# A change to a kernel

A Trainium2 kernel in raw Bass. Each change is traced through the code before it is run; then its result is given, and at the end why.

## The inputs

From the reference program:

~~~python
D_MODEL = 2048
BATCH = 1
SEQ = 256
DEPTH = 1
HEAD_DIM = 128
A_Q_HEADS = 8
A_KV_HEADS = 2
A_GROUP = A_Q_HEADS // A_KV_HEADS
A_HALF_WINDOW = 128
B_PATTERNS = ((128, 1), (512, 4), (2048, 16))
B_GROUPS = 3
B_HEADS_PER_GROUP = 4
B_HEADS = B_GROUPS * B_HEADS_PER_GROUP
B_HALF_SPAN = 64
N_BUCKETS = 32
MAX_DISTANCE = 1024
N_ATTN_HEADS = A_Q_HEADS + B_HEADS
PEER_HEADS = 8
PEER_NKEYS = 128
PEER_EXPERTS = PEER_NKEYS * PEER_NKEYS
PEER_QDIM = 256
PEER_TOPK = 16
PEER_TOKEN_BLOCK = 128
EPS = 1e-6
A_Q_W = A_Q_HEADS * HEAD_DIM
A_KV_W = A_KV_HEADS * HEAD_DIM
B_W = B_HEADS * HEAD_DIM
B_OUT_W = B_HEADS_PER_GROUP * HEAD_DIM
IN_WIDTH = A_Q_W + 2 * A_KV_W + 3 * B_W + 2 * D_MODEL
kernel_name = "hybrid_gated_swa_dilated_peer"
_drawn_inputs = setup_inputs
def setup_inputs(seed: int = 0) -> dict:
    key = jax.random.key(seed)
    ks = jax.random.split(key, 16)
    f32 = jnp.float32
    nrm = lambda k, shape, scale: jax.random.normal(k, shape, f32) * scale
    return {
        "x": nrm(ks[0], (BATCH, SEQ, D_MODEL), 1.0),
        "rel_bias": nrm(ks[1], (N_BUCKETS, N_ATTN_HEADS), 0.5),
        "norm_mix_g": 1.0 + nrm(ks[2], (DEPTH, D_MODEL), 0.01),
        "w_in": nrm(ks[3], (DEPTH, D_MODEL, IN_WIDTH), D_MODEL ** -0.5),
        "sink_a": nrm(ks[4], (DEPTH, A_Q_HEADS), 0.5),
        "w_oa": nrm(ks[5], (DEPTH, A_Q_W, D_MODEL), A_Q_W ** -0.5),
        "w_ob": nrm(ks[6], (DEPTH, B_OUT_W, D_MODEL), B_OUT_W ** -0.5),
        "w_out": nrm(ks[7], (DEPTH, D_MODEL, D_MODEL), D_MODEL ** -0.5),
        "norm_ffn_g": 1.0 + nrm(ks[8], (DEPTH, D_MODEL), 0.01),
        "peer_wq": nrm(ks[9], (DEPTH, D_MODEL, PEER_HEADS * PEER_QDIM), D_MODEL ** -0.5),
        "peer_keys": nrm(ks[10], (DEPTH, PEER_HEADS, 2, PEER_NKEYS, PEER_QDIM // 2), (PEER_QDIM // 2) ** -0.5),
        "peer_u": nrm(ks[11], (DEPTH, PEER_EXPERTS, D_MODEL), D_MODEL ** -0.5),
        "peer_v": nrm(ks[12], (DEPTH, PEER_EXPERTS, D_MODEL), PEER_HEADS ** -0.5),
        "norm_final_g": 1.0 + nrm(ks[13], (D_MODEL,), 0.01),
    }
def setup_inputs(seed=0):
    import zlib
    import numpy as np
    out = dict(_drawn_inputs(seed))
    spreads = {}
    factors = {'norm_mix_g': 6.396, 'sink_a': 8.0, 'norm_ffn_g': 22.984, 'norm_final_g': 30.776}
    for name, (base, spread) in spreads.items():
        noise = np.random.default_rng([zlib.crc32(name.encode()), seed]).standard_normal(out[name].shape)
        drawn = base * np.exp(spread * noise) if base else spread * noise
        out[name] = __import__('jax').numpy.asarray(drawn.astype(out[name].dtype))
    for name, factor in factors.items():
        out[name] = (out[name] * factor).astype(out[name].dtype)
    return out
~~~

## The kernel

This version passes the check below. Parts that the changes do not touch are left out, as marked.

~~~python
from contextlib import ExitStack
import numpy as np
import concourse.bass as bass
from concourse import mybir
F32 = mybir.dt.float32
F32R = mybir.dt.float32r
BF16 = mybir.dt.bfloat16
U32 = mybir.dt.uint32
ALU = mybir.AluOpType
ACT = mybir.ActivationFunctionType
AX = mybir.AxisListType
P = 128
T = 256
TT = T // P
D = 2048
KT = D // P
# ... lines 17 to 25 left out
PH, NK, TOPK = 8, 128, 16
# ... lines 27 to 31 left out
RAW, LOS = 4, 2
BODY = 4
N_QK, N_V, N_GATE = A_Q + B_H + A_KV + B_H, A_KV + B_H, 2 * KT
CHUNKS = {"qk": 2 * N_QK, "v": 2 * N_V, "gate": 2 * N_GATE, "o": KT + KT // 2,
          "out": 2 * KT, "pq": 2 * HC, "u": 2 * NK, "down": 2 * NK}
BLOCKS = {"qk": N_QK, "v": N_V, "gate": N_GATE, "o": KT, "out": KT, "pq": HC, "u": NK}
CHUNK0, BLOCK0 = {}, {}
_c = _b = 0
for _n in CHUNKS:
    CHUNK0[_n], BLOCK0[_n] = _c, _b
# ... lines 42 to 67 left out
    for g in range(B_G):
        kinds[1 + g, A_Q + g * B_S:A_Q + (g + 1) * B_S] = 1.0
    return kinds
UR = TT * PH + 1
U0 = UR + 2
# ... lines 73 to 78 stand in the diff
O_ORDER = [("a", 0), ("b", 0), ("a", 1)]
for _n in range(1, KT // 2):
    O_ORDER += [("b", _n), ("a", 2 * _n), ("a", 2 * _n + 1)]
O_DONE = [()] * len(O_ORDER)
for _c, (_kind, _n) in enumerate(O_ORDER):
# ... lines 84 to 89 left out
class Steps:
    def __init__(self, eng, sem):
        self.eng, self.sem, self.base, self.n, self.it, self.per, self.first = eng, sem, 0, 0, None, 0, 0
    def loop(self, it, per, first=0):
        self.it, self.per, self.first, self.n = it, per, first, 0
# ... lines 95 to 97 left out
        self.it, self.n = None, 0
    def did(self, ins):
        ins.then_inc(self.sem, 1)
        self.n += 1
        return ins
# ... lines 103 to 118 left out
    for it in range(1, peel):
# ... lines 120 to 140 left out
def build(nc, A, out):
    with ExitStack() as ctx:
        def sem(name):
            return ctx.enter_context(nc.semaphore(name))
        total = nc.sbuf_bytes_remaining // 32 * 32 - 32
        ctx.enter_context(nc.sbuf_tensor("slab", [P, total], mybir.dt.uint8))
# ... lines 147 to 152 left out
        def at(name, off, shape, dt=F32):
            return nc.alloc_sbuf_tensor_at(name, shape, dt, offset=off)
        raw = [at(f"raw{i}", RING + i * 4 * KB, [P, CW]) for i in range(RAW)]
        hi = [at(f"hi{i}", RING + (4 + i) * 4 * KB, [P, CW], F32R) for i in range(RAW)]
# ... lines 157 to 165 left out
        upper = [small(f"upper{i}", [P, T]) for i in range(2)]
        ident_at = misc[0]
        ident = small("ident", [P, P])
        ones = small("ones", [P, P])
        iota128 = small("iota128", [P, P])
# ... lines 171 to 174 left out
        stat = small("stat", [P, 8])
        group_max = small("group_max", [P, TT, B_G])
        one_at = misc[0]
        gate_t = small("gate_t", [P, T])
        rstd_in = nc.alloc_sbuf_tensor_at("rstd_in", [P, T], F32, offset=one_at)
# ... lines 180 to 185 stand in the diff
        v_nat = at("v_nat", ARENA + 34 * KB, [P, TT, N_V, HD])
        gates = at("gates", ARENA + 48 * KB, [P, 2 * KT, T])
        bias = at("bias", ARENA + 80 * KB, [P, HEADS, N_BIAS])
        prob = at("prob", ARENA + 110 * KB, [P, 2, B_G, T])
        prob_t = at("prob_t", ARENA + 116 * KB, [P, B_G, TT, T])
# ... lines 191 to 210 left out
        keys_sb = at("keys_sb", ARENA + 80 * KB, [P, HC, NK])
# ... lines 212 to 236 left out
        ps = [ctx.enter_context(nc.psum_tensor(f"ps{i}", [P, 512], F32)) for i in range(8)]
# ... lines 238 to 241 left out
        raw_landed = [sem(f"raw_landed{i}") for i in range(RAW)]
        hi_ready = sem("hi_ready")
        lo_ready = sem("lo_ready")
        chunk_used = sem("chunk_used")
        upper_ready = sem("upper_ready")
        block_summed = sem("block_summed")
# ... lines 248 to 269 left out
        x1_turned, x1_copied, x1_out = sem("x1_turned"), sem("x1_copied"), sem("x1_out")
        key_scores, score_ready, top_ready, top_kept = (
            sem("key_scores"), sem("score_ready"), sem("top_ready"), sem("top_kept"))
        best_ready, soft_ready, found_ready = sem("best_ready"), sem("soft_ready"), sem("found_ready")
# ... lines 274 to 282 stand in the diff
            sem("x2_in"), sem("g_final_in"), sem("x2_ready"), sem("x2_sq"), sem("y_ready"), sem("y_out"))
        block = ctx.enter_context(nc.Block())
        def flat(ap):
            return ap.rearrange("p a t -> p (a t)")
        def pick1(t, i):
            return flat(t[:, bass.ds(i, 1), :])
        @block.sync
        def _(sp):
            def load(name, it, s, first=False):
                c = CHUNK0[name] + BODY * it + s
                if not first:
                    sp.wait_ge(lo_ready, c - RAW + 1)
                src = A["w_" + name][bass.ds(BODY * it + s, 1), :, :].rearrange("a p n -> p (a n)")
                sp.dma_start(raw[s][:], src).then_inc(raw_landed[s], 16)
# ... lines 297 to 351 left out
            sp.dma_start(x1_dram.ap(), x1_nat[:].rearrange("p a d -> p (a d)")).then_inc(x1_out, 16)
# ... lines 353 to 357 left out
            sp.wait_ge(x1_out, 16)
# ... lines 359 to 374 left out
        def _(pool):
            pool.wait_ge(rescaled, 1)
            pool.wait_ge(block_summed, BLOCK0["v"] + 2)
            with pool.Fori(0, A_Q) as h:
                pool.wait_ge(scores_done, h + 1)
                nc.gpsimd.tensor_copy(q_now[:, 0, :], pick1(qk, h)).then_inc(q_staged, 1)
            with pool.Fori(0, B_S) as s:
                pool.wait_ge(scores_done, s + A_Q + 1)
                heads = qk[:, A_Q:A_Q + B_H, :].rearrange("p (g s) t -> p g s t", s=B_S)
                nc.gpsimd.tensor_copy(q_now[:], heads[:, :, bass.ds(s, 1), :].rearrange("p g a t -> p g (a t)")
# ... lines 385 to 387 left out
                for tt in range(TT):
                    vs = v_nat[:, tt, A_KV:, :].rearrange("p (g s) d -> p g s d", s=B_S)
                    nc.gpsimd.tensor_copy(v_now[:, tt, :, :], vs[:, :, bass.ds(s, 1), :].rearrange("p g a d -> p g (a d)")
                                          ).then_inc(v_staged, 1)
            pool.wait_ge(x1_ready, KT)
            nc.gpsimd.iota(iota16[:], [[1, TOPK]], base=0, channel_multiplier=0,
                           allow_small_or_imprecise_dtypes=True).then_inc(iota_ready, 1)
            pool.wait_ge(rstd_done, 1)
            for q in range(4):
                part = slice(4 * q, 4 * q + 4)
# ... lines 398 to 427 stand in the diff
                slot = s % RAW
                a.wait_ge(raw_landed[slot], it * 16 + (cb // 4 + s // 4) * 16 + 16)
                a.wait_ge(chunk_used, it * BODY + cb + s + 1)
                nc.scalar.copy(hi[slot][:], raw[slot][:]).then_inc(hi_ready, 1)
            def upper_of(b, e, used, multiplied_to=None):
                a.wait_ge(chunk_used, used + RAW)
                if multiplied_to is not None:
                    a.wait_ge(multiplied, multiplied_to)
                a.wait_ge(block_summed, b + 1)
                nc.scalar.copy(upper[e][:], ps[e][:, T:2 * T]).then_inc(upper_ready, 1)
            def body(name, it, after=None, used_by=None):
                c0, b0 = CHUNK0[name], BLOCK0[name]
                for s in range(BODY):
                    hi_of(c0, it, s + 2)
                    if name == "pq":
                        if s % 2:
                            n, e = it * 2 + s // 2, s // 2
                            a.wait_ge(chunk_used, it * BODY + c0 + s + 1 + RAW)
                            a.wait_ge(key_scores, n + 1)
                            nc.scalar.copy(query[e][:], ps[e][:, 0:T]).then_inc(block_summed, 1)
                    elif s % 2:
                        upper_of(it * 2 + b0 + s // 2, s // 2, it * BODY + c0 + s + 1,
                                 it * 2 + s // 2 - J_KEPT + 1 if used_by else None)
                    if after:
                        after(it, s)
            for ring in (vn_ready, score_ready, top_kept):
                a.sem_inc(ring, 2)
            a.sem_inc(o_ready, 1)
# ... lines 456 to 468 left out
            def line_and_root(it, s):
                if s == 1:
                    a.wait_ge(line_sum, 1)
                    nc.scalar.copy(line_sb[:], ps[6][0:HEADS, :]).then_inc(line_ready, 1)
# ... lines 473 to 479 left out
            def keep_v(it, s):
                if s % 2:
                    n, e = it * 2 + s // 2, s // 2 % 2
                    a.wait_ge(vt_turned, n + 3)
                    nc.scalar.copy(v_nat[:, :, bass.ds(n, 1), :].rearrange("p t a d -> p t (a d)"),
                                   ps[6 + e][:, 0:T].rearrange("p (t d) -> p t d", t=TT)).then_inc(vn_ready, 1)
            left = run(a, body, "v", (keep_v, 3), carry=True)
            def heads_a(h, s):
# ... lines 488 to 494 left out
                if s == 2:
                    a.wait_ge(prob_turned, h + 2)
                    nc.scalar.copy(prob_t[:, 0, :, :], ps[3][:].rearrange("p (k q) -> p k q", k=TT)).then_inc(prob_copied, 1)
                if s == 3:
                    a.wait_ge(pv_done, h + 1)
                    nc.scalar.copy(pick1(qk, h), ps[5][:, 0:T]).then_inc(o_ready, 1)
# ... lines 501 to 503 left out
            def slot(s4, last=False):
                def heads_b(half):
                    def f(it, s):
                        if last and half == 1 and s < 3:
# ... lines 508 to 510 left out
                            nc.scalar.copy(att[:, lo_:hi_, 0:T], qk[:, lo_:hi_, :]).then_inc(att_hi, 1)
# ... lines 512 to 521 left out
                        if half == 1 and s == 3:
                            a.wait_ge(pv_done, s4 + A_Q + 1)
                            nc.scalar.copy(pick1(qk, s4 + A_Q), ps[5][:, 0:T]).then_inc(o_ready, 1)
# ... lines 525 to 532 left out
            nc.scalar.copy(att[:, A_Q + B_S - 1, 0:T], qk[:, A_Q + B_S - 1, :]).then_inc(att_hi, 1)
            def sigmoid_of(n):
                a.wait_ge(block_summed, BLOCK0["gate"] + KT + n + 3)
                both = gates[:].rearrange("p (k n) t -> p k n t", k=2)[:, :, n, :]
                nc.scalar.activation(both, both, ACT.Sigmoid).then_inc(sig_ready, 1)
            def keep_merged(c):
                for n in O_DONE[c]:
                    a.wait_ge(merged_ready, n + 1)
                    nc.scalar.copy(move[:, n, 0:T], merged[n % 4][:]).then_inc(merged_hi, 1)
# ... lines 542 to 553 left out
            def keep_raw(it, s):
                if s % 2:
                    n = it * 2 + s // 2
                    a.wait_ge(x1_ready, n + 1)
                    nc.scalar.activation(move2[:, bass.ds(n, 1), 0:T].rearrange("p a t -> p (a t)"), pick1(x1, n), ACT.Copy,
                                         scale=g_ffn[:, bass.ds(n, 1)]).then_inc(raw_hi, 1)
            def square(it, s):
                if s % 2:
                    n = it * 2 + s // 2
                    a.wait_ge(sq_added, n + 1)
                    nc.scalar.activation(sq1[s // 2 % 2][:], pick1(x1, n), ACT.Square).then_inc(x1_sq, 1)
# ... lines 565 to 567 left out
            def root2(it, s):
# ... lines 569 to 573 left out
                if it == 2 and s == 2:
                    a.wait_ge(rstd_turned, 1)
                    nc.scalar.copy(rstd_tok[:], ps[5][:, 0:T].rearrange("p (t k) -> p t k", t=TT)[:, :, 0]).then_inc(rstd_kept, 1)
# ... lines 577 to 588 left out
            def keep_scores(it, s):
                if s % 2:
# ... lines 591 to 593 left out
                    nc.scalar.copy(score[e][:], ps[6 + e][:, 0:T].rearrange("p (t k) -> p t k", t=TT)).then_inc(score_ready, 1)
            def keep_top(it, s):
                if s % 2:
                    n, e = it * 2 + s // 2, s // 2 % 2
                    a.wait_ge(top_ready, n + 3)
                    nc.scalar.copy(top_s[:].rearrange("p t h c k -> p t (h c) k")[:, :, bass.ds(n, 1), :]
                                   .rearrange("p t a k -> p t (a k)"), top_now[e][:])
                    nc.scalar.copy(top_i[:].rearrange("p t h c k -> p t (h c) k")[:, :, bass.ds(n, 1), :]
                                   .rearrange("p t a k -> p t (a k)"), idx_now[e][:]).then_inc(top_kept, 1)
            left = run(a, body, "pq", (root2, 0), (keep_h2, 0), (turned, 3), (keep_scores, 3), (keep_top, 4),
                       carried=left, carry=True, peel=CHUNKS["pq"] // BODY)
            def gelu_of(j, e, dst):
                a.wait_ge(block_summed, j + BLOCK0["u"] + 3)
                nc.scalar.activation(dst, upper[e][:], ACT.Gelu).then_inc(act_ready, 1)
            def gelu_kept(it, s):
                if s == 0:
                    gelu_of(it * 2 - 1, 1, pick1(act, it * 2 - 1))
                if s == 2:
                    gelu_of(it * 2, 0, pick1(act, it * 2))
            a.wait_ge(x1_out, 16)
            body("u", 0, lambda it, s: (carried_out(left, s), gelu_kept(it, s) if s else None))
            with a.Fori(1, UR) as it:
                body("u", it, gelu_kept)
            a.wait_ge(best_ready, UR)
            for tt in range(TT):
                nc.scalar.activation(found_g[:, tt, :], found_g[:, tt, :], ACT.Exp, scale=rstd_tok[:, tt:tt + 1]
                                     ).then_inc(soft_ready, 1)
            def gelu_and_gates(it, s):
                gelu_kept(it, s)
# ... lines 623 to 628 stand in the diff
                if s == 0:
# ... lines 630 to 642 stand in the diff
                for s in range(BODY):
                    if not (last and s >= 2):
                        hi_of(c0, it, s + 2)
                    if s % 2 == 0 and not (last and s == 2):
                        act_hi_of(it * 2 + s // 2 + 1, (s // 2 + 1) % 2)
            with a.Fori(0, CHUNKS["down"] // BODY - 1) as it:
                down(it)
            down(CHUNKS["down"] // BODY - 1, last=True)
# ... lines 651 to 658 left out
        def _(v):
            me = Steps(v, dve_step)
            did, wait = me.did, me.wait
            def lo_of(cb, it, s):
                v.wait_ge(hi_ready, it * BODY + cb + s + 1)
                v.wait_ge(chunk_used, it * BODY + cb + s - LOS + 1 + RAW)
                nc.vector.tensor_tensor(lo[s % LOS][:], raw[s % RAW][:], hi[s % RAW][:].bitcast(F32), ALU.subtract
                                        ).then_inc(lo_ready, 1)
            def sum_of(name, n, bank, dst):
                v.wait_ge(upper_ready, n + (UPPER0[name] + 1))
                nc.vector.tensor_tensor(dst, ps[bank][:, 0:T], upper[bank][:], ALU.add).then_inc(block_summed, 1)
            def normed_sum_of(b, bank, dst):
                v.wait_ge(upper_ready, b + 1)
                nc.vector.tensor_tensor(upper[bank][:], ps[bank][:, 0:T], upper[bank][:], ALU.add).then_inc(halves_added, 1)
                v.wait_ge(halves_added, b + 1)
                nc.vector.tensor_tensor(dst, upper[bank][:], rstd_in[:], ALU.mult).then_inc(block_summed, 1)
# ... lines 675 to 677 left out
            def root_of(m, w, r, n):
                v.wait_ge(root_ready, n)
                for o, x0, x1_ in ((w, r, r), (w, w, m)):
                    did(nc.vector.tensor_tensor(o, x0, x1_, ALU.mult))
                    wait()
                did(nc.vector.tensor_scalar(w, w, -0.5, 1.5, ALU.mult, ALU.add))
                wait()
                did(nc.vector.tensor_tensor(r, r, w, ALU.mult))
                wait()
            def settle():
                v.sem_inc(settled, 1)
            def body(name, it, after=None):
                for s in range(BODY):
                    lo_of(CHUNK0[name], it, s + 1)
                    if after:
                        after(it, s)
# ... lines 694 to 700 stand in the diff
            def x_lo(k):
                v.wait_ge(x_hi, k + 1)
                ins = nc.vector.scalar_tensor_tensor(out=move[:, k, T:2 * T], in0=x_t[:, k, :], scalar=g_mix[:, k:k + 1],
                                                     in1=move[:, k, 0:T].bitcast(F32), op0=ALU.mult, op1=ALU.subtract)
                if k % 4 == 3:
                    ins.then_inc(move_ready, 1)
# ... lines 707 to 711 left out
            def rest_of_x(it, s):
                if not isinstance(it, int) or it:
# ... lines 714 to 727 left out
            def norm1():
# ... lines 729 to 732 left out
                v.wait_ge(block_summed, BARE + 2)
                nc.vector.tensor_tensor(qk[:, 0:BARE, :], qk[:, 0:BARE, :],
                                        rstd_in[:].unsqueeze(1).to_broadcast([P, BARE, T]), ALU.mult).then_inc(rescaled, 1)
                v.sem_inc(halves_added, BARE)
# ... lines 737 to 797 left out
            def slot(s4, last=False):
                def heads_b(half):
                    def f(it, s):
# ... lines 801 to 808 left out
                        if half == 0 and s == 2:
# ... lines 810 to 812 left out
                            if last:
                                v.sem_inc(bias_used, 1)
# ... lines 815 to 834 left out
            def weigh(c):
                kind, i = O_ORDER[c]
                v.wait_ge(chunk_used, CHUNK0["o"] + c + 1 + RAW)
# ... lines 838 to 842 left out
                else:
                    v.wait_ge(sig_ready, i + 1)
                    nc.vector.tensor_tensor(merged[i % 4][:], ps[i % 2][:, 0:T], gates[:, i, :], ALU.mult
                                            ).then_inc(block_summed, 1)
                for n in O_DONE[c]:
                    v.wait_ge(block_summed, BLOCK0["o"] + n + 3)
# ... lines 849 to 873 left out
            def keep_x1(it, s):
                if s % 2:
                    n = it * 2 + s // 2
                    sum_of("out", n, s // 2 % 2, pick1(x1, n))
                    v.wait_ge(block_summed, n + BLOCK0["out"] + 3)
                    nc.vector.tensor_tensor(pick1(x1, n), pick1(x1, n), pick1(x_again, n), ALU.add).then_inc(x1_ready, 1)
# ... lines 880 to 885 left out
            def split_raw(it, s):
                if s % 2:
                    n = it * 2 + s // 2
                    v.wait_ge(raw_hi, n + 1)
                    nc.vector.scalar_tensor_tensor(
# ... lines 891 to 893 left out
                        op0=ALU.mult, op1=ALU.subtract).then_inc(raw_ready, 1)
            left = run(v, body, "out", (keep_x1, 1), (split_raw, 2), (add_square, 2), carried=left, carry=True)
            def norm2(it, s):
# ... lines 897 to 901 left out
                if it == 1 and s == 1:
                    root_of(mean[:], work[:], rstd[:], 2)
                    v.sem_inc(rstd_done, 1)
# ... lines 905 to 983 left out
            v.sem_inc(best_ready, 1)
            body("u", 0, lambda it, s: (carried_out(left, s), keep_u(it, s) if s else None))
            me.flat()
            v.wait_ge(iota_ready, 1)
            v.wait_ge(top_kept, HC + 2)
            with v.Fori(1, UR) as it:
# ... lines 990 to 992 left out
            def divide(it, s):
                keep_u(it, s)
                if s == 1:
# ... lines 996 to 1001 left out
                    nc.vector.tensor_tensor(g, g, soft_sum[:].unsqueeze(2).to_broadcast([P, TT * PH, TOPK]), ALU.mult
                                            ).then_inc(found_ready, 1)
            def first_ones(it, s):
                keep_u(it, s)
                if s == 3:
                    v.wait_ge(found_turned, 3)
# ... lines 1008 to 1027 stand in the diff
                if s == 3:
                    multiplied_of(it * 2, 0)
            def spread_gates(it, s, last=False):
                g = it - U0
# ... lines 1032 to 1052 stand in the diff
                    multiply_u(it, s)
                body("u", it, keep_and_multiply)
            sum_of("u", NK - 1, 1, upper[1][:])
            multiplied_of(NK - 1, 1)
            def act_lo_of(j, r):
                v.wait_ge(act_hi_ready, j + 1)
                nc.vector.tensor_tensor(act_lo[r][:], pick1(act, j), act_hi[r][:].bitcast(F32), ALU.subtract
                                        ).then_inc(act_lo_ready, 1)
            act_lo_of(0, 0)
            def down(it, last=False):
                for s in range(BODY):
                    if not (last and s == 3):
                        lo_of(CHUNK0["down"], it, s + 1)
                    if s % 2 == 0 and not (last and s == 2):
                        act_lo_of(it * 2 + (s // 2 + 1), (s // 2 + 1) % 2)
            with v.Fori(0, CHUNKS["down"] // BODY - 1) as it:
                down(it)
            down(CHUNKS["down"] // BODY - 1, last=True)
            v.wait_ge(x2_in, 16)
            for tt in range(TT):
                v.wait_ge(down_done, tt + 1)
                for c in range(4):
                    x = x2[:, tt, c * 512:(c + 1) * 512]
                    nc.vector.tensor_tensor(x, ps[4 * tt + c][:], x, ALU.add).then_inc(x2_ready, 1)
            v.wait_ge(g_final_in, 16)
            for tt in range(TT):
# ... lines 1079 to 1083 left out
                for c in range(2):
                    half = slice(c * D // 2, (c + 1) * D // 2)
                    nc.vector.scalar_tensor_tensor(out=y[:, tt, half], in0=x2[:, tt, half], scalar=r, in1=g_final[:, half],
                                                   op0=ALU.mult, op1=ALU.mult).then_inc(y_ready, 1)
        @block.tensor
        def _(pe):
            def products(c, slot, lslot, items, last, there=None):
                def highs():
                    for n, (bank, col, m, begins, ends) in enumerate(items):
                        if there and not last:
                            there(n)
                        ins = nc.tensor.matmul(ps[bank][:], hi[slot][:, col:col + P], m, start=begins, stop=ends)
                    return ins
                def lows():
                    for n, (bank, col, m, begins, ends) in enumerate(items):
                        if there and last:
                            there(n)
                        ins = nc.tensor.matmul(ps[bank][:, 0:T], lo[lslot][:, col:col + P], m[:, 0:T], start=False,
                                               stop=False, skip_group_check=True)
                    return ins
                if last:
                    pe.wait_ge(lo_ready, c + 1)
                    lows()
                    ins = highs()
                else:
# ... lines 1109 to 1111 left out
                    ins = lows()
                ins.then_inc(chunk_used, 1)
            def added(c, slot, lslot, items, last, there=None):
                pe.wait_ge(lo_ready, c + 1)
                for n, (bank, col, m, first, last) in enumerate(items):
                    if there:
                        there(n)
                    for w, x, begins, ends in ((hi[slot], m[:, 0:T], first, False), (lo[lslot], m[:, 0:T], False, False),
                                               (hi[slot], m[:, T:2 * T], False, last)):
                        ins = nc.tensor.matmul(ps[bank][:, 0:T], w[:, col:col + P], x, start=begins, stop=ends)
                ins.then_inc(chunk_used, 1)
            def body(name, it, src=move, after=None, before=None, there=None, how=products):
                c0, b0 = CHUNK0[name], BLOCK0[name]
                for s in range(BODY):
                    b = it * 2 + (b0 + s // 2)
                    half = s % 2
                    items = [(s // 2, k * P, src[:, 8 * half + k, :], half == 0 and k == 0, half == 1 and k == 7)
                             for k in range(8)]
                    if before:
                        before(it, s)
                    if s % 2 == 0:
                        pe.wait_ge(block_summed, b + 1)
                    how(it * BODY + (c0 + s), s % RAW, s % LOS, items, s % 2 == 1, there(it, s) if there else None)
                    if after:
                        after(it, s)
            def after_body(name, it, after):
                body(name, it, after=after)
            pe.sem_inc(chunk_used, RAW)
            pe.sem_inc(vt_turned, 2)
# ... lines 1141 to 1147 stand in the diff
                        pe.wait_ge(move_ready, first + 2 * s + 2)
                return f
            def x_there(it, s):
                def f(n):
                    if s < 2 and n % 4 == 0:
                        pe.wait_ge(move_ready, 2 * s + n // 4 + 1)
                return f
            def line_and_squares(it, s):
                if s == 0:
                    pe.wait_ge(small_in, 16 * 3)
                    nc.tensor.matmul(ps[6][0:HEADS, :], table_sb[:], rows_sb[:], start=True, stop=True).then_inc(line_sum, 1)
                if s == 2:
                    pe.wait_ge(consts, 1)
                    pe.wait_ge(ssq_ready, 1)
                    for half in range(2):
                        ins = nc.tensor.matmul(ps[5][:, 0:T], ones[:], x_sq[:, half, :], start=half == 0, stop=half == 1)
                    ins.then_inc(ssq_sum, 1)
            body("qk", 0, there=x_there)
            body("qk", 1, after=line_and_squares)
            with pe.Fori(2, CHUNKS["qk"] // BODY) as it:
# ... lines 1168 to 1170 left out
            def turn_v(it, s):
                if s % 2:
                    n, e = it * 2 + s // 2, s // 2 % 2
                    pe.wait_ge(block_summed, n + (BLOCK0["v"] + 3))
                    pe.wait_ge(vn_ready, n + 1)
                    for tt in range(TT):
                        ins = nc.tensor.transpose(ps[6 + e][:, tt * P:(tt + 1) * P], v_t[e][:, tt * P:(tt + 1) * P], ident[:])
                    ins.then_inc(vt_turned, 1)
            left = run(pe, after_body, "v", (turn_v, 2), carry=True)
            def scores(n, q, k, banks):
                pe.wait_ge(q_staged, n + 1)
                for g in range(q):
                    for u in range(2):
                        ins = nc.tensor.matmul(ps[banks + g][:, u * T:(u + 1) * T], q_now[:, g, u * P:(u + 1) * P], k(g),
                                               start=True, stop=True)
                ins.then_inc(scores_done, 1)
            def turn_p(n, groups, bank):
                pe.wait_ge(prob_ready, n * 2 + 2)
                for g in range(groups):
                    for k in range(TT):
                        for u in range(2):
                            ins = nc.tensor.transpose(ps[bank + g][:, k * T + u * P:k * T + (u + 1) * P],
                                                      prob[:, u, g, k * P:(k + 1) * P], ident[:])
                ins.then_inc(prob_turned, 1)
            def times_v(n, copied, groups, val):
                pe.wait_ge(prob_copied, copied)
                pe.wait_ge(o_ready, n + 1)
                for g in range(groups):
                    for k in range(TT):
                        ins = nc.tensor.matmul(ps[5][:, 0:T], val(g, k), prob_t[:, g, k, :], start=g == 0 and k == 0,
                                               stop=g == groups - 1 and k == TT - 1)
                ins.then_inc(pv_done, 1)
# ... lines 1203 to 1226 left out
            for c, (kind, i) in enumerate(O_ORDER):
                if kind == "a":
                    pe.wait_ge(block_summed, BLOCK0["o"] + i + 1)
# ... lines 1230 to 1250 left out
            def squares_and_turns(it, s):
                if it == 0 and s == 3:
                    pe.wait_ge(sq_added, KT + 2)
                    nc.tensor.matmul(ps[5][:, 0:T], ones[:], ssq[:], start=True, stop=True).then_inc(ssq_sum, 1)
                if it == 2 and s == 0:
                    pe.wait_ge(rstd_done, 1)
                    for tt in range(TT):
                        ins = nc.tensor.transpose(ps[5][:, tt * P:(tt + 1) * P], rstd[:, tt * P:(tt + 1) * P], ident[:])
                    ins.then_inc(rstd_turned, 1)
                k = it * BODY + s - TURN0
                if s % 2 and 0 <= k < KT:
# ... lines 1262 to 1264 left out
                    for k in range(4):
                        ins = nc.tensor.transpose(ps[TURN_BANKS[n % TURNS]][:, k * P:(k + 1) * P],
                                                  x1[:, n % 4 * 4 + k, n // 4 * P:(n // 4 + 1) * P], ident[:])
                    ins.then_inc(x1_turned, 1)
            def score_keys(it, s):
                if s % 2:
                    n, e = it * 2 + s // 2, s // 2 % 2
                    pe.wait_ge(block_summed, n + (BLOCK0["pq"] + 3))
                    pe.wait_ge(score_ready, n + 1)
                    for tt in range(TT):
                        ins = nc.tensor.matmul(ps[6 + e][:, tt * NK:(tt + 1) * NK], query[e][:, tt * P:(tt + 1) * P],
                                               pick1(keys_sb, n), start=True, stop=True)
                    ins.then_inc(key_scores, 1)
# ... lines 1278 to 1280 left out
            def pq_body(name, it, after):
                body(name, it, src=move2, after=after, before=pq_there, there=raw_there, how=added)
            left = run(pe, pq_body, "pq", (squares_and_turns, 0), (score_keys, 2), carry=True, peel=CHUNKS["pq"] // BODY)
            pe.wait_ge(h2_ready, KT)
            body("u", 0, after=lambda it, s: carried_out(left, s))
            with pe.Fori(1, UR + 1) as it:
                body("u", it)
            pe.wait_ge(found_ready, 1)
            for n, t in enumerate((found_g[:], found_ij[:, 0, :, :], found_ij[:, 1, :, :])):
                for tt in range(TT):
                    ins = nc.tensor.transpose(ps[4 + n][:, tt * P:(tt + 1) * P], t[:, tt, :], ident[:])
                ins.then_inc(found_turned, 1)
            body("u", UR + 1)
# ... lines 1294 to 1312 stand in the diff
                nc.tensor.matmul(ps[b][:], zero[:, 0:P], zero[:], start=True, stop=False)
            def down(s, tt, last=False):
                r = s // 2
                for n, (a, w) in enumerate(((act_hi[r], hi[s]), (act_hi[r], lo[s % LOS]), (act_lo[r], hi[s]))):
                    for c in range(2):
                        stop = last and n == 2
                        ins = nc.tensor.matmul(ps[4 * tt + 2 * (s % 2) + c][:], a[:, tt * P:(tt + 1) * P],
                                               w[:, c * 512:(c + 1) * 512], start=False, stop=stop,
                                               skip_group_check=not stop)
                return ins
            def down_there(it, s):
                pe.wait_ge(lo_ready, it * BODY + (CHUNK0["down"] + s + 1))
                if s % 2 == 0:
                    pe.wait_ge(act_lo_ready, it * 2 + (s // 2 + 1))
            def down_body(it, steps):
                for s in steps:
                    down_there(it, s)
                    for tt in range(TT):
                        ins = down(s, tt)
                    ins.then_inc(chunk_used, 1)
            last = CHUNKS["down"] // BODY - 1
            with pe.Fori(0, last) as it:
# ... lines 1335 to 1393 left out
~~~

## The check

Each version is built for the chip and then run in the instruction-level simulator with its race detector on. The run must end, and the outputs must be finite and agree with the reference within bounds. A version can fail by a data race, a semaphore race, a deadlock, NaN or inf, wrong values, a read of memory that it has not written, or a refusal by the build. The simulator fills memory that was never written with NaN and refuses most reads of bytes that still belong to an earlier tile. The race detector takes semaphore waits and drains, with what follows from them, as order. Queue order serves between TensorE's matmuls and transposes, except in the row-tile case below; on another engine it does not order a compute instruction's write after an earlier compute instruction's read, whatever the distance. It also counts as data races, when nothing orders them, two engines on one PSUM bank and 32-partition quadrant, reads included; two matmuls from different row tiles of one tiling mode into one bank and quadrant; and two Pool instructions in which different Q7 cores both read or both write the same 16 partitions, the cores being counted from each operand's start partition. A wait on an engine's compute instruction covers its earlier compute instructions. Most reads of SBUF or PSUM bytes last written under another tensor's name are refused, padding included.

## Change 1, to the kernel above

~~~diff
--- before.py
+++ after.py
@@ -73,6 +73,12 @@
 J_KEPT = 2 * U0 - 1
 PAIRS = T // 2
 UG = U0 + PAIRS // BODY
+SPREAD_BANKS = (2, 3, 4, 7)
+SPREADS = len(SPREAD_BANKS)
+def pairs_before(j):
+    return min(max(0, 2 * (j - J_KEPT + 1)), PAIRS)
+def blocks_before(n):
+    return J_KEPT + n // 2
 TURN_BANKS = (2, 3, 4)
 TURNS = len(TURN_BANKS)
 TURN0 = 2 * BODY
@@ -180,6 +186,7 @@
         one_i = small("one_i", [P, 2, P])
         one_j = [small(f"one_j{i}", [P, 2, P]) for i in range(2)]
         zero = nc.alloc_sbuf_tensor_at("zero", [P, 512], BF16, offset=ident_at)
+        j_t = nc.alloc_sbuf_tensor_at("j_t", [P, T], F32, offset=ident_at)
         act_hi = [at(f"act_hi{i}", one_at + i * KB, [P, T], F32R) for i in range(2)]
         act_lo = [at(f"act_lo{i}", one_at + (2 + i) * KB, [P, T], F32R) for i in range(2)]
         qk = at("qk", ARENA, [P, N_QK, T])
@@ -274,9 +281,8 @@
         picked, picked_row = sem("picked"), sem("picked_row")
         iota_ready, found_turned, experts_ready = sem("iota_ready"), sem("found_turned"), sem("experts_ready")
         act_ready, move_free = sem("act_ready"), sem("move_free")
-        one_i_ready, one_j_ready, gates_spread, gated = (
-            sem("one_i_ready"), sem("one_j_ready"), sem("gates_spread"), sem("gated"))
-        one_j_gated, act_ones, multiplied = sem("one_j_gated"), sem("act_ones"), sem("multiplied")
+        one_i_ready, one_j_ready, gates_spread = sem("one_i_ready"), sem("one_j_ready"), sem("gates_spread")
+        gated, g_copied, multiplied = sem("gated"), sem("g_copied"), sem("multiplied")
         act_hi_ready, act_lo_ready = sem("act_hi_ready"), sem("act_lo_ready")
         zero_ready, down_done = sem("zero_ready"), sem("down_done")
         x2_in, g_final_in, x2_ready, x2_sq, y_ready, y_out = (
@@ -398,30 +404,26 @@
                 nc.gpsimd.tensor_tensor(xr[:, part, :], x1[:, part, :], rstd[:].unsqueeze(1).to_broadcast([P, 4, T]),
                                         ALU.mult).then_inc(xr_ready, 1)
             pool.wait_ge(xr_ready, 4)
-            pool.wait_ge(chunk_used, CHUNK0["u"] + RAW)
-            pool.wait_ge(x1_out, 16)
-            nc.gpsimd.memset(act[:, J_KEPT:80, :], 1.0).then_inc(act_ones, 1)
-            nc.gpsimd.memset(act[:, 116:NK, :], 1.0).then_inc(act_ones, 1)
             rows = top_i[:].rearrange("p t h c k -> p (t h) c k")
             pool.wait_ge(top_kept, HC + 2)
             with pool.Fori(0, TT * PH) as it:
                 pool.wait_ge(picked, it + 1)
                 r = rows[:, bass.ds(it, 1), :, :].rearrange("p a c k -> p (a c) k").unsqueeze(2).to_broadcast([P, 2, TOPK, TOPK])
                 nc.gpsimd.tensor_tensor(pick_b[:], pick[:], r, ALU.mult).then_inc(picked_row, 1)
-                nc.gpsimd.tensor_copy(pick1(act, it + 80).rearrange("p (a t) -> p a t", a=TT),
-                                      ones[:].unsqueeze(1).to_broadcast([P, TT, P])).then_inc(act_ones, 1)
             pool.wait_ge(found_turned, 3)
             nc.gpsimd.iota(iota128[:], [[1, P]], base=0, channel_multiplier=0,
                            allow_small_or_imprecise_dtypes=True).then_inc(iota_ready, 1)
-            nc.gpsimd.memset(act[:, 96:116, :], 1.0).then_inc(act_ones, 1)
-            pool.wait_ge(act_ones, TT * PH + 3)
+            pool.wait_ge(iota_ready, 2)
+            pool.wait_ge(experts_ready, 2)
+            for n in range(PAIRS):
+                if n >= 2:
+                    pool.wait_ge(gates_spread, n - 1)
+                for t in (2 * n, 2 * n + 1):
+                    ins = nc.gpsimd.tensor_scalar(one_j[n % 2][:, t % 2, :], iota128[:], j_t[:, t:t + 1], gate_t[:, t:t + 1],
+                                                  ALU.is_equal, ALU.mult)
+                ins.then_inc(one_j_ready, 1)
+            pool.wait_ge(gates_spread, PAIRS)
             nc.gpsimd.memset(zero[:], 0.0).then_inc(zero_ready, 1)
-            pool.wait_ge(experts_ready, 1)
-            with pool.Fori(0, PAIRS // BODY) as it:
-                for s in range(BODY):
-                    pool.wait_ge(one_j_ready, it * BODY + (s + 1))
-                    g = gate_t[:, bass.ds(it * 2 * BODY + 2 * s, 2)].unsqueeze(2).to_broadcast([P, 2, P])
-                    nc.gpsimd.tensor_tensor(one_j[s % 2][:], one_j[s % 2][:], g, ALU.mult).then_inc(one_j_gated, 1)
         @block.scalar
         def _(a):
             def hi_of(cb, it, s):
@@ -623,6 +625,7 @@
                 if s == 2:
                     a.wait_ge(found_turned, 3)
                     nc.scalar.copy(gate_t[:], ps[4][:, 0:T]).then_inc(experts_ready, 1)
+                    nc.scalar.copy(j_t[:], ps[6][:, 0:T]).then_inc(experts_ready, 1)
             body("u", UR, gelu_kept)
             body("u", UR + 1, gelu_and_gates)
             def gelu(it, s):
@@ -630,13 +633,32 @@
                     gelu_of(it * 2 - 1, 1, upper[1][:])
                 if s == 2:
                     gelu_of(it * 2, 0, upper[0][:])
-            with a.Fori(U0, CHUNKS["u"] // BODY) as it:
+            def gelu_split(j, e):
+                t = 2 * pairs_before(j)
+                a.wait_ge(block_summed, j + BLOCK0["u"] + 3)
+                if t < T:
+                    nc.scalar.activation(act[:, j, t:T], upper[e][:, t:T], ACT.Gelu)
+                nc.scalar.activation(upper[e][:, 0:t], upper[e][:, 0:t], ACT.Gelu).then_inc(act_ready, 1)
+            def keep_gates(it, s):
+                n = (it - U0) * BODY + s
+                j = blocks_before(n)
+                a.wait_ge(gates_spread, n + 1)
+                nc.scalar.copy(act[:, j:NK, 2 * n:2 * n + 2].rearrange("p j u -> p u j"),
+                               ps[SPREAD_BANKS[s]][:, 0:2 * P].rearrange("p (u j) -> p u j", u=2)[:, :, j:NK]
+                               ).then_inc(g_copied, 1)
+                if s == 0:
+                    gelu_split(it * 2 - 1, 1)
+                if s == 2:
+                    gelu_split(it * 2, 0)
+            for it in range(U0, UG):
+                body("u", it, keep_gates, used_by=multiplied)
+            with a.Fori(UG, CHUNKS["u"] // BODY) as it:
                 body("u", it, gelu, used_by=multiplied)
             gelu_of(NK - 1, 1, upper[1][:])
             def act_hi_of(j, r):
                 a.wait_ge(chunk_used, j * 2 + CHUNK0["down"] - 2 + RAW)
                 nc.scalar.copy(act_hi[r][:], pick1(act, j)).then_inc(act_hi_ready, 1)
-            a.wait_ge(gated, PAIRS + 2)
+            a.wait_ge(gated, PAIRS)
             act_hi_of(0, 0)
             def down(it, last=False):
                 c0 = CHUNK0["down"]
@@ -694,7 +716,6 @@
             v.sem_inc(block_summed, 2)
             v.sem_inc(top_ready, 2)
             v.sem_inc(sq_added, 2)
-            v.sem_inc(gated, 2)
             v.sem_inc(multiplied, 2)
             nc.vector.memset(ones[:], 1.0).then_inc(consts, 1)
             v.wait_ge(g_in, 16)
@@ -1008,20 +1029,28 @@
                     v.wait_ge(iota_ready, 2)
                     ones_of(0, 0)
             def ones_of(it, s):
-                e = s % 2
-                v.wait_ge(gates_spread, it * BODY + (s + 2))
-                for dst, src, ready in ((one_i, ps[5], one_i_ready), (one_j[e], ps[6], one_j_ready)):
-                    x = src[:, bass.ds(it * 2 * BODY + 2 * s, 2)].unsqueeze(2).to_broadcast([P, 2, P])
-                    nc.vector.tensor_tensor(dst[:], x, iota128[:].unsqueeze(1).to_broadcast([P, 2, P]), ALU.is_equal
-                                            ).then_inc(ready, 1)
+                n = it * BODY + s
+                if n:
+                    v.wait_ge(gates_spread, n)
+                x = ps[5][:, 2 * n:2 * n + 2].unsqueeze(2).to_broadcast([P, 2, P])
+                nc.vector.tensor_tensor(one_i[:], x, iota128[:].unsqueeze(1).to_broadcast([P, 2, P]), ALU.is_equal
+                                        ).then_inc(one_i_ready, 1)
             def gated_of(it, s):
-                v.wait_ge(gates_spread, it * BODY + (s + 3))
-                a2 = act[:, :, bass.ds(it * 2 * BODY + 2 * s, 2)].rearrange("p j u -> p u j")
-                nc.vector.tensor_tensor(a2, a2, ps[2 + s % 2][:, 0:2 * P].rearrange("p (u j) -> p u j", u=2), ALU.mult
-                                        ).then_inc(gated, 1)
-            def multiplied_of(j, e):
+                n = it * BODY + s
+                j = blocks_before(n)
+                v.wait_ge(g_copied, n + 1)
+                v.wait_ge(act_ready, j)
+                a2 = act[:, 0:j, 2 * n:2 * n + 2].rearrange("p j u -> p u j")
+                nc.vector.tensor_tensor(a2, a2, ps[SPREAD_BANKS[s]][:, 0:2 * P].rearrange("p (u j) -> p u j", u=2)[:, :, 0:j],
+                                        ALU.mult).then_inc(gated, 1)
+            def multiplied_of(j, e, t=T):
                 v.wait_ge(act_ready, j + 1)
-                nc.vector.tensor_tensor(pick1(act, j), pick1(act, j), upper[e][:], ALU.mult).then_inc(multiplied, 1)
+                row = pick1(act, j)
+                nc.vector.tensor_tensor(row[:, 0:t], row[:, 0:t], upper[e][:, 0:t], ALU.mult).then_inc(multiplied, 1)
+            def multiply_split(it, s):
+                if s % 2:
+                    j, e = it * 2 - (s == 1), 1 if s == 1 else 0
+                    multiplied_of(j, e, 2 * pairs_before(j))
             def multiply_u(it, s):
                 if s == 1:
                     multiplied_of(it * 2 - 1, 1)
@@ -1032,21 +1061,14 @@
                 if not (last and s == 3):
                     ones_of(g if s < 3 else g + 1, (s + 1) % BODY)
                 keep_u(it, s)
-                v.wait_ge(gated, g * BODY + (s + 2))
-                if s % 2 == 0:
-                    v.wait_ge(multiplied, g * 2 + (s // 2 + 2))
                 gated_of(g, s)
-                if s % 2:
-                    v.wait_ge(gated, g * BODY + (s + 3))
-                    multiply_u(it, s)
+                multiply_split(it, s)
             body("u", UR, divide)
             body("u", UR + 1, first_ones)
-            v.wait_ge(act_ones, TT * PH + 3)
-            v.wait_ge(act_ready, J_KEPT)
-            with v.Fori(U0, UG - 1) as it:
+            for it in range(U0, UG - 1):
                 body("u", it, spread_gates)
             body("u", UG - 1, lambda it, s: spread_gates(it, s, last=True))
-            v.wait_ge(gated, PAIRS + 2)
+            v.wait_ge(g_copied, PAIRS)
             with v.Fori(UG, CHUNKS["u"] // BODY) as it:
                 def keep_and_multiply(it, s):
                     keep_u(it, s)
@@ -1141,7 +1163,6 @@
             pe.sem_inc(scores_done, 1)
             pe.sem_inc(prob_turned, 1)
             pe.sem_inc(key_scores, 2)
-            pe.sem_inc(gates_spread, 2)
             def norm_there(first):
                 def f(it, s):
                     if s < 2:
@@ -1294,19 +1315,22 @@
             def spread_gates(it, s):
                 n = (it - U0) * BODY
                 pe.wait_ge(one_i_ready, n + (s + 1))
-                pe.wait_ge(one_j_gated, n + (s + 1))
-                pe.wait_ge(gated, n + (s + 1))
+                pe.wait_ge(one_j_ready, n + (s + 1))
+                if not (isinstance(it, int) and it == U0):
+                    pe.wait_ge(gated, n + (s + 1 - SPREADS))
                 for u in range(2):
-                    ins = nc.tensor.matmul(ps[2 + s % 2][:, u * P:(u + 1) * P], one_i[:, u, :], one_j[s % 2][:, u, :],
+                    ins = nc.tensor.matmul(ps[SPREAD_BANKS[s]][:, u * P:(u + 1) * P], one_i[:, u, :], one_j[s % 2][:, u, :],
                                            start=True, stop=True)
                 ins.then_inc(gates_spread, 1)
-            with pe.Fori(U0, UG) as it:
+            pe.wait_ge(experts_ready, 2)
+            body("u", U0, before=spread_gates)
+            with pe.Fori(U0 + 1, UG) as it:
                 body("u", it, before=spread_gates)
             with pe.Fori(UG, CHUNKS["u"] // BODY) as it:
                 body("u", it)
             pe.drain().then_inc(move_free, 1)
             pe.wait_ge(zero_ready, 1)
-            pe.wait_ge(gated, PAIRS + 2)
+            pe.wait_ge(gated, PAIRS)
             for b in (2, 3, 4, 5, 6, 7, 0, 1):
                 if b == 0:
                     pe.wait_ge(block_summed, BLOCK0["u"] + BLOCKS["u"] + 2)
~~~

### Trace

1. Hunks, in order.
   - Constants: SPREAD_BANKS (2,3,4,7), `pairs_before`, `blocks_before`.
   - New `j_t` [P,256] F32 at `ident_at`.
   - Semaphores: `g_copied` in; `one_j_gated`, `act_ones` out.
   - Pool: the fills of `act` with 1.0 go, and with them its waits on `chunk_used` and `x1_out`. It now builds gated `one_j` by `tensor_scalar`; `zero` is written after `gates_spread` 128.
   - Scalar: copies ps[6] to `j_t`; `keep_gates` and `gelu_split` run over 32 unrolled bodies.
   - Vector: `ones_of` makes only `one_i`; `gated_of` covers rows 0:j; `multiply_split` is added; the waits on `act_ones` and `act_ready` J_KEPT go.
   - PE: four-bank spread, `experts_ready` 2, the `gated` wait shifted by 4, the preset of 2 gone.

2. Constants. UR=17, U0=19, J_KEPT=37, PAIRS=128, UG=51; u has 64 bodies. `blocks_before(n)`=37+n//2 gives 37, 37, 38 for n=0,1,2 and 100 for n=127. `pairs_before(j)`=2(j-36) gives 2 for j=37, 4 for 38, 128 for 100. Pair n is below `pairs_before(j)` exactly when j >= 37+n//2, so every cell (row j, pair n) belongs to one side only.

3. Values. For j=37, t=4. Columns 4:256 get gelu in `act` and are gated by pairs n>=2, whose `0:j` includes row 37. Columns 0:4 get gates from pairs 0 and 1, then `multiplied_of(37, 1, 4)`. Middle, j=60: t=96; pair 47 has blocks_before 60 (copied), pair 48 has 61 (gated). Last, j=100: t=256, so `if t < T` skips the first activation. Row 101 onward takes the full product at it=51, s=1. Each cell is gate times gelu once.

4. Are the gates in `act` before the multiply? At it=19, s=1, `gated_of` waits `g_copied` 2, and j=37 needs pairs 0 and 1. At s=3, j=38 needs four and `g_copied` 4 was just waited. At it=50, s=3, j=100 needs 128 and n=127 waits 128. The tail loop waits `g_copied` PAIRS.

5. Is gelu present before gating? `v.wait_ge(act_ready, j)`: n=0 needs 37, which covers row 36; n=2 needs 38, raised by `gelu_split(37)`; n=127 needs 100, covering row 99. The first activation has no increment, but the second one's covers earlier Scalar work. No Vector instruction reads an `act` cell written by Vector in this phase, so no same-engine read-after-write appears.

6. Do Scalar and Vector writes of `act` meet? Scalar copy n takes rows 37+n//2 up, in columns 2n:2n+2. Vector's row 37 multiply is in columns 0:4, while Scalar copy 2 starts at row 38. Row 38 is multiplied in slot 3 and copy 4 starts at row 39. They are disjoint even as whole row ranges.

7. `upper` reuse. `upper_of(39)` at it=19, s=3 waits `multiplied` 39-37+1=3, preset 2 plus the j=37 multiply, which waited `act_ready` 38 and so covers both activations. With the J_KEPT wait gone, is Scalar's read in gelu 36 (it=18, s=2) ordered before its write in `upper_of(38)` (it=19, s=1)? `hi_of` at slot (18,3) makes chunk (19,1) after that read; Vector's lo waits its `hi_ready`, PE waits `lo_ready`, and `upper_of` waits that chunk's `chunk_used`. That chain closes the question.

8. Banks. Spread n writes bank s; Scalar waits `gates_spread` n+1, Vector waits `g_copied` n+1, and PE's n+4 waits `gated` n+1 (it=20, s=0: 4+1-4=1). The two readers of one bank are therefore serialized, as the Trainium skill requires per bank and quadrant. First use: bank 4 is read into `gate_t`, and bank 7 was read for key scores by Scalar; PE's `experts_ready` 2 covers both. Bank 6 has only the Scalar reader before the final accumulators, bank 5 only Vector, whose last `ones_of` precedes the last `gated`.

9. `one_i` has one buffer. `ones_of(n)` waits `gates_spread` n, so spreads 0..n-1 have completed. `one_j[n%2]` waits n-1, so spread n-2 is done. With presets removed, PE's first wait is `one_i_ready` 1 and `one_j_ready` 1, both reachable: `first_ones` gives the first, Pool the second.

10. Deadlock trial. Vector slot n waits spread n, which PE issues before chunk n and which needs `one_i` n from Vector slot n-1 and `gated` n-3. Scalar slot n waits the same spread and, when odd, chunk n, whose lo came from Vector slot n-1. `gelu_split` at s=0 needs the sum of it*2-1; the body of `keep_u` is not printed, but Vector calls it ahead of `gated_of`. Vector s=3 needs `act_ready` 39, which Scalar gives in s=2. PE chunk (it,2) needs block it*2-1 summed, and `ones_of` ahead of that sum needs only spread (it,0). The first, middle and last bodies have this shape, without a cycle.

11. Is `experts_ready` 2 reachable? Scalar raises it at (18,2) after `found_turned` 3, issued by PE before body 18. PE's body 19 is not needed for it. Pool's iota also follows `found_turned` 3.

12. `j_t` bytes: 1024 per partition over `ident` and `ones`, 512 each, the same span as `zero`. `ident` is last read by the found transposes; PE's `ones` sums are earlier, and Pool's reads of `ones` are removed. Scalar waits `found_turned` 3 before writing, which also follows Vector through `found_ready`. Pool overwrites with `zero` after `gates_spread` 128, which depends on `one_j_ready` 128 and hence on its own last `j_t` read.

13. Legality. Pool's `tensor_scalar` has SBUF operands only, with two [P,1] pointer scalars both fp32. Scalar reads fp32 PSUM. Vector's gating has one PSUM input.

14. Removed Pool waits and the memory under `act`. The layout of `act` is not printed. Scalar's first write to rows 37:128 follows `gates_spread` 1, which follows Pool's picks, the found transposes and Vector's selection; Scalar itself waited `x1_out` before body u. Pool's pick writes follow `picked`, whose Vector predecessors include lo work after Scalar's `x1_out` wait. The former wait for rows 96:116, `found_turned` 3, is also implied.

15. Tail. `act_hi[0]` lies on `gate_t`: `gated` 128 implies `gates_spread` 128 and Pool's last read. `act_lo` on `one_j` follows `act_hi_ready`. `act_hi_of(0)` and `act_hi_of(1)` read rows gated by then; row 2 waits for two down chunks, which need `act_lo_of(0)`, issued after `multiplied_of(127)`. PE's bank clearing waits `gated` 128. Both printed `gated` waits for PAIRS, Scalar's and PE's, dropped the +2; unprinted SP lines cannot be checked.

16. Weighing. No printed line yields a fault. The riskiest new access is Scalar's copy from the spread bank into `act` while Vector updates neighbouring rows; `v.wait_ge(g_copied, n + 1)`, the row split and PE's shifted `gated` wait close it. The remaining risk is in unprinted allocations or waits. The forecast is a pass.

Verdict before the run: it passes the check (chance of passing: 84 in 100).

### Result

The version passed the check. It also gave the right result on a Trainium2 chip.

## Why change 1 passed

A near version failed with a data race:

~~~text
PsumBankConflict: PSUM bank conflict (core 0): DVE READ(ps2) and the earlier Activation READ(ps2) both use PSUM bank 2, partitions 0-31, and nothing orders them: the earlier instruction is Activation instruction #761 and engine DVE is only synchronized with Activation instructions through #759.
Prior Instruction I-2472 : ACT TensorCopy wait:S[gates_spread]>=1 out=[dt.float32@act_138_set+9472:[[32768, 128], [1, 2], [256, 91]]] in=[dt.float32@ps2_set+37:[[512, 128], [128, 2], [1, 91]]]  update:S[g_copied]++1
[cut]
~~~

From that version to this one:

~~~diff
--- before.py
+++ after.py
@@ -1039,5 +1039,5 @@
                 n = it * BODY + s
                 j = blocks_before(n)
-                v.wait_ge(gates_spread, n + 1)
+                v.wait_ge(g_copied, n + 1)
                 v.wait_ge(act_ready, j)
                 a2 = act[:, 0:j, 2 * n:2 * n + 2].rearrange("p j u -> p u j")
@@ -1051,5 +1051,4 @@
                 if s % 2:
                     j, e = it * 2 - (s == 1), 1 if s == 1 else 0
-                    v.wait_ge(g_copied, pairs_before(j))
                     multiplied_of(j, e, 2 * pairs_before(j))
             def multiply_u(it, s):
@@ -1320,5 +1319,4 @@
                 if not (isinstance(it, int) and it == U0):
                     pe.wait_ge(gated, n + (s + 1 - SPREADS))
-                    pe.wait_ge(g_copied, n + (s + 1 - SPREADS))
                 for u in range(2):
                     ins = nc.tensor.matmul(ps[SPREAD_BANKS[s]][:, u * P:(u + 1) * P], one_i[:, u, :], one_j[s % 2][:, u, :],
@@ -1334,5 +1332,4 @@
             pe.wait_ge(zero_ready, 1)
             pe.wait_ge(gated, PAIRS)
-            pe.wait_ge(g_copied, PAIRS)
             for b in (2, 3, 4, 5, 6, 7, 0, 1):
                 if b == 0:
~~~

Each spread bank now has two readers on different engines. For pair 0, PE writes `ps[2]`. Scalar copies columns `j:NK` of it into `act`, and Vector multiplies rows `0:j` by the other columns. Columns being disjoint does not help: the Trainium skill states that ScalarE and VectorE reading one bank and 32-partition quadrant together collide, reads against reads included.

What keeps it right is `v.wait_ge(g_copied, n + 1)` in `gated_of`. Scalar's copy raises `g_copied` on completion, so Vector's read of the bank starts only after it.

The near version had `v.wait_ge(gates_spread, n + 1)` there. Its message shows the Scalar copy I-2472 with `wait:S[gates_spread]>=1`, the same value that released Vector for n = 0. Its `ps2_set+37` and count 91 are columns 37 to 127. DVE was synchronized only through Activation #759, not the copy #761, hence the conflict on bank 2.

The same wait serves PE's reuse of the bank. `gated` n+1 now implies `g_copied` n+1, so `pe.wait_ge(gated, n + (s + 1 - SPREADS))` alone orders the next spread after both readers, and the separate `g_copied` wait could go.

The trace in hindsight. The forecast was right. Step 8 decided it: Scalar waits `gates_spread` n+1, Vector waits `g_copied` n+1, and PE's spread n+4 waits `gated` n+1; recounted at it=20, s=0 this gives 4+1-4=1. Step 16 named the same wait as the closing line. Recounted and holding: 37 and 100 for `blocks_before`, t=96 at row 60, `multiplied` 3 before `upper` is written for row 39, the third split row. Step 10 rested on the unprinted body of `keep_u`, step 14 on the unprinted layout of `act`, and step 15 left the SP lines open. The pass settles these for the checker; the correct chip output shows no visible harm there.

To carry over. When a change makes two engines read different columns of one PSUM bank, check that one reader waits on the other's completion, not merely on the matmul that filled the bank, and that the next matmul into the bank waits on the last reader of that chain.
